# A change to a kernel

A Trainium2 kernel in raw Bass. Each change is traced through the code before it is run; then its result is given, and at the end why.

## The inputs

From the reference program:

~~~python
D_MODEL = 1024
BATCH = 1
SEQ = 1024
DEPTH = 1
CHUNK = 64
Q_BLOCK = 128
EPS = 1e-6
MAX_STREAM_OFFSET = 4096
D_RNN = D_MODEL
LRU_BLOCK_W = 256
LRU_BLOCKS = D_RNN // LRU_BLOCK_W
CONV_W = 4
LRU_C = 8.0
MLA_HEADS = 16
V_HEAD = D_MODEL // MLA_HEADS
QK_NOPE = 64
QK_ROPE = 32
QK_HEAD = QK_NOPE + QK_ROPE
Q_LORA = 768
KV_LORA = 256
ROPE_THETA = 10000.0
N_BRANCH = 2
IN_SPLITS = (D_RNN, D_RNN, Q_LORA, KV_LORA, QK_ROPE, N_BRANCH * D_MODEL)
D_IN = sum(IN_SPLITS)
N_GROUPS = 4
EXPERTS_PER_GROUP = 8
N_EXPERTS = N_GROUPS * EXPERTS_PER_GROUP
TOP_K = 2
D_EXPERT = 256
MOE_BLOCK = 128
D_MIX = D_MODEL
HG_WIDTH = D_MIX // 2
HG_HEADS = 4
HG_DK = HG_WIDTH // HG_HEADS
HG_DV = HG_WIDTH // HG_HEADS
HG_CHUNK = 64
POOL_WIDTH = D_MIX - HG_WIDTH
POOL_WINDOWS = (2, 4, 8, 16)
POOL_GROUPS = len(POOL_WINDOWS)
POOL_CG = POOL_WIDTH // POOL_GROUPS
IN_COLS = 4 * HG_WIDTH + POOL_WIDTH
N_EXPERTS_2 = 64
TOP_K_2 = 8
N_GROUP = 8
TOPK_GROUP = 4
ROUTED_SCALE = 2.5
LN_EPS = 1e-5
def setup_inputs(seed=0):
    out = dict(first_inputs(seed))
    for name, value in second_inputs(seed + 1).items():
        if name != "x":
            out[name + "_2"] = value
    return out
def setup_inputs(seed=0):
    import zlib
    import numpy as np
    out = dict(_drawn_inputs(seed))
    spreads = {}
    factors = {'lru_ba': 8.0,
     'lru_bx': 5.554,
     'q_a_g': 3.809,
     'q_norm_g': 7.464,
     'k_norm_g': 3.047,
     'router_group_b': 4.269,
     'router_expert_b': 3.017,
     'router_bias_2': 2.818}
    for name, (base, spread) in spreads.items():
        noise = np.random.default_rng([zlib.crc32(name.encode()), seed]).standard_normal(out[name].shape)
        drawn = base * np.exp(spread * noise) if base else spread * noise
        out[name] = __import__('jax').numpy.asarray(drawn.astype(out[name].dtype))
    for name, factor in factors.items():
        out[name] = (out[name] * factor).astype(out[name].dtype)
    return out
~~~

## The kernel

This version passes the check below. Parts that the changes do not touch are left out, as marked.

~~~python
from contextlib import ExitStack
import numpy as np
import concourse.bass as bass
from concourse import mybir
F32 = mybir.dt.float32
I32 = mybir.dt.int32
U32 = mybir.dt.uint32
ALU = mybir.AluOpType
ACT = mybir.ActivationFunctionType
AX = mybir.AxisListType.X
P = 128
S = 1024
D = 1024
T = S // P
C = D // P
BANK = 512
# ... lines 17 to 21 left out
HEADS, NOPE, ROPE, VH = 16, 64, 32, 64
QK = NOPE + ROPE
Q_LORA, KV_LORA = 768, 256
ROPE_THETA = 10000.0
E1, GROUPS1, K1 = 32, 4, 2
E2, GROUPS2, K2, TOPG2 = 64, 8, 8, 4
F_EXP = 256
PART = P // 2
# ... lines 30 to 38 left out
def start_at_one(eng, *sems):
    for sem in sems:
        eng.sem_inc(sem, 1)
class Steps:
    def __init__(self, eng, sem, base=0):
        self.eng, self.sem, self.base, self.n = eng, sem, base, 0
# ... lines 45 to 50 left out
def phase(nc):
    ctx = ExitStack()
    ns = Names()
    ns.ctx = ctx
# ... lines 55 to 64 left out
    ns.sb = lambda name, shape, dt=F32: ctx.enter_context(nc.sbuf_tensor(f"{name}_{n}", shape, dt))
# ... lines 66 to 74 left out
def begin(nc, A, G, gain_of, dst, mask_d, wcol, wgate):
    ph = phase(nc)
    with ph.ctx:
# ... lines 78 to 128 left out
        def _(pe):
            pe.wait_ge(loaded, 16 * len(VROW))
            pe.wait_ge(made, 4)
            nc.tensor.transpose(vps[:, 0:VROWS], vrow[:], G.ident[0:VROWS, 0:VROWS]).then_inc(vec_t, 1)
# ... lines 133 to 141 left out
        def _(a):
# ... lines 143 to 151 left out
            for to, src in ((G.qg, A["q_norm_g"]), (G.kg, A["k_norm_g"])):
                a.dma_start(to[:], src.to_broadcast([P, src.shape[1]])).then_inc(G.rows_in, 16)
# ... lines 154 to 166 left out
        def _(v):
# ... lines 168 to 181 left out
            for t in range(T):
# ... lines 183 to 190 left out
                d.tensor_scalar(diag[:, t % 2, :], G.ident[:], rstd[:, one], None, ALU.mult).then_inc(diag_ready, 1)
# ... lines 192 to 195 left out
    first, n = VROW[name]
# ... lines 197 to 209 left out
def lru(nc, A, G, spare, sum_d, y_d, wcol, wgate, w_low, ps):
    ph = phase(nc)
    B = LRU_W // P
# ... lines 213 to 217 left out
    with ph.ctx:
# ... lines 219 to 248 left out
        def _(sp):
            sp.dma_start(w_low, w_in[:, :, 2 * D:2 * D + Q_LORA + KV_LORA + ROPE]).then_inc(G.low_in, 16)
            with sp.Fori(0, NBLK - 1) as b:
                for k in range(3):
                    sp.wait_ge(group_ready, b * GROUPS + k + 1)
                    sp.dma_start(wcol[:, k], w_in[:, :, bass.ds((b + 1) * LRU_W + COL[k], LRU_W)]).then_inc(w_in_sem[k], 16)
                sp.wait_ge(group_ready, b * GROUPS + GROUPS)
                for k, src in enumerate((wa_d, wx_d)):
                    sp.dma_start(wgate[:, k], src[bass.ds(b + 1, 1)].rearrange("o p c n -> p (o c) n")).then_inc(wg_in, 16)
        @block.gpsimd
        def _(pool):
            nc.gpsimd.memset(zero[:], 0.0).then_inc(cleared, 1)
            pool.wait_ge(cleared, 1)
            for rows in spare:
                pool.dma_start(rows[S:S + P, :], zero[:, 0:rows.shape[1]]).then_inc(zero_out, 16)
# ... lines 264 to 266 left out
            pool.wait_ge(zero_out, 16 * (len(spare) + T + 1 + NB1 - S * K1 // P))
# ... lines 268 to 346 left out
        def _(v):
# ... lines 348 to 411 left out
            with v.Fori(0, NBLK) as b:
# ... lines 413 to 453 left out
                d.tensor_tensor(G.ya[:, bass.ds(b * B, B), :], hh[:], gate[:], ALU.mult).then_inc(block_done, 1)
                assert st.n == N_STEPS, st.n
def persistent(nc, ctx):
    G = Names()
    sb = lambda name, shape, dt=F32: ctx.enter_context(nc.sbuf_tensor(name, shape, dt))
    G.h = sb("h", [P, T, D])
    G.vec = sb("vec", [P, VROWS])
    G.ident = sb("ident", [P, P])
    G.ones = sb("ones", [P, P])
    G.tri = sb("tri", [P, P])
    G.iota = sb("iota", [P, P])
    G.tok = sb("tok", [P, T])
    G.qg = sb("qg", [P, QK])
    G.kg = sb("kg", [P, QK])
    G.sin = sb("sin", [P, T, ROPE // 2])
    G.cos = sb("cos", [P, T, ROPE // 2])
    G.decay = sb("decay", [P, C])
    G.posi = sb("posi", [P, T], I32)
    G.y_slot = sb("y_slot", [P, T, K1], I32)
    G.y_share = sb("y_share", [P, T, K1])
    return G
def low_rank(nc, G, pe, acc, w_low, t):
    pe.wait_ge(G.low_in, 16)
    for k in range(3):
        c0, width = k * (Q_LORA // 2), Q_LORA // 2 if k < 2 else KV_LORA + ROPE
# ... lines 479 to 482 left out
def mla_project(nc, A, G, qk_d, v_d, w_low, ps):
    ph = phase(nc)
# ... lines 485 to 487 left out
    HALF_Q = Q_LORA // 2
    KV_W = KV_LORA + ROPE
# ... lines 490 to 492 left out
    TURN = 4
    with ph.ctx:
# ... lines 495 to 503 left out
        stage = ph.sb("stage", [QK, 4, 2 * TURN, P])
# ... lines 505 to 529 left out
        def _(sp):
            sp.dma_start(w_uq[:], A["w_uq"].rearrange("l (c p) n -> p (l c) n", p=P)).then_inc(w_in1, 16)
            sp.dma_start(w_ukv[:], A["w_ukv"].rearrange("l (c p) n -> p (l c) n", p=P)).then_inc(w_in2, 16)
            for t in range(T):
                sp.wait_ge(acc_taken, number["up", t, NQ + NKV - 1] + 1)
                sp.dma_start(v_d[t * P:(t + 1) * P, :], vv[:].rearrange("p h d -> p (h d)")).then_inc(v_out, 16)
                for n in range(TURNS // 2):
                    sp.wait_ge(ht_taken, t * TURNS + 2 * n + 2)
                    s, first = divmod(n * 2 * TURN, HEADS)
                    sp.dma_start(qk_d[s, first:first + 2 * TURN, :, t * P:(t + 1) * P].rearrange("h p t -> p h t"),
                                 stage[:, n]).then_inc(st_out[n], 16)
# ... lines 541 to 544 left out
        def _(pe):
            def low_groups(t):
                for k in range(3):
# ... lines 548 to 551 left out
                    width = HALF_Q if k < 2 else KV_W
# ... lines 553 to 592 left out
            pe.sem_inc(acc_ready, 3)
# ... lines 594 to 602 left out
        def _(a):
            s = nc.scalar
            st = Steps(a, act)
            def take_low(t):
                if t:
                    a.wait_ge(tr_ready, t)
                for k in range(3):
# ... lines 610 to 616 left out
                    width = HALF_Q if k < 2 else KV_LORA
                    s.activation(low[:, c0:c0 + width], acc[:, n % 4, 0:width], ACT.Copy).then_inc(acc_taken, 1)
# ... lines 619 to 725 left out
def attention(nc, A, G, qk_d, v_d, mask_d, w_gate):
    ph = phase(nc)
# ... lines 728 to 743 left out
    with ph.ctx:
# ... lines 745 to 777 left out
        def _(sp):
            def load(head, u):
                sp.dma_start(qk[0:QK, u], qk_h[bass.ds(head, 1)].rearrange("o p s t -> p (o s) t")).then_inc(qk_in[u], 16)
            def load_values(pair, u):
                sp.dma_start(vv[:, u], v_rows[bass.ds(pair, 1)].rearrange("o p t d -> p (o t) d")).then_inc(v_in[u], 16)
# ... lines 783 to 881 left out
        def _(v):
# ... lines 883 to 887 left out
            def scale(s):
                one = slice(s % 8, s % 8 + 1)
# ... lines 890 to 914 left out
def merge(nc, A, G, rows_d, logits, w_gate):
    ph = phase(nc)
    HC = C // 2
    with ph.ctx:
# ... lines 919 to 922 left out
        W_ROUTE = GROUPS1 + E1
# ... lines 924 to 936 left out
        block = ph.ctx.enter_context(nc.Block())
# ... lines 938 to 940 left out
        def _(sp):
# ... lines 942 to 951 left out
            with nc.allow_non_contiguous_dma("small router matrices"):
                for name, n in (("router_group_w", GROUPS1), ("router_expert_w", E1)):
# ... lines 954 to 956 left out
            for t in range(T):
                sp.wait_ge(rows_ready, t + 1)
                sp.dma_start(rows_d[t * P:(t + 1) * P, 0:D], rows[:, t % 2, :]).then_inc(row_out[t % 2], 16)
# ... lines 960 to 962 left out
        def _(pe):
# ... lines 964 to 976 left out
            def turn(t):
# ... lines 978 to 980 left out
                for c in range(C):
                    last = nc.tensor.transpose(tp[:, c, :], rows[:, t % 2, c * P:(c + 1) * P], G.ident[:])
                last.then_inc(turned, 1)
            def route(t):
# ... lines 985 to 987 left out
                for kc in range(C):
                    for half in range(2):
                        at = t * P + half * PART
                        last = nc.tensor.matmul(lps[half * PART:(half + 1) * PART, t, :], G.ya[:, kc, at:at + PART],
# ... lines 992 to 1027 left out
        def _(v):
# ... lines 1029 to 1040 left out
            for t in range(T):
                v.wait_ge(o_ready, t + 1)
                d.tensor_tensor(G.x2[:, t, :], G.x2[:, t, :], ps_o[:, t % 2, :], ALU.add).then_inc(o_taken, 1)
                one = slice(t, t + 1)
# ... lines 1045 to 1064 left out
def load_head(sp, A, G, h, n):
    w_in = A["w_in_2"].rearrange("l (c p) (k h n) -> (l h) p c k n", p=P, h=HG_HEADS, n=P)
    sp.dma_start(G.w_head[:, n], w_in[bass.ds(h, 1), :, :, [1, 0, 2, 3][n], :].rearrange("o p c n -> p (o c) n")
# ... lines 1068 to 1072 left out
def take_sums(nc, A, G, y_d, rows, cols, near):
    ph = phase(nc)
    with ph.ctx:
# ... lines 1076 to 1080 left out
        block = ph.ctx.enter_context(nc.Block())
        @block.gpsimd
        def _(pool):
            for t in range(T):
                for k, (to, came) in enumerate(((near, near_in), (far, far_in))):
                    nc.gpsimd.indirect_dma_start(to[:, t, :], None, y_d, bass.IndirectOffsetOnAxis(
# ... lines 1087 to 1092 left out
        def _(pe):
            for t in range(T):
# ... lines 1095 to 1097 left out
                for c in range(C):
                    last = nc.tensor.transpose(tp[:, t % 2, c, :], rows[:, t, c * P:(c + 1) * P], G.ident[:])
# ... lines 1100 to 1117 left out
def route1(nc, A, G, lg):
    ph = phase(nc)
    PER = E1 // GROUPS1
    with ph.ctx:
        bias = ph.sb("bias", [P, GROUPS1 + E1])
# ... lines 1123 to 1134 left out
        block = ph.ctx.enter_context(nc.Block())
        @block.sync
        def _(sp):
            sp.dma_start(bias[:, 0:GROUPS1], A["router_group_b"].to_broadcast([P, GROUPS1])).then_inc(loaded, 16)
            sp.dma_start(bias[:, GROUPS1:], A["router_expert_b"].to_broadcast([P, E1])).then_inc(loaded, 16)
            for e in range(W_EARLY):
# ... lines 1141 to 1149 left out
        def _(v):
            d = nc.vector
            st = Steps(v, dve)
            W = GROUPS1 + E1
            v.wait_ge(loaded, 32)
            st(d.tensor_tensor(lg, lg, bias[:, None, :].to_broadcast([P, T, W]), ALU.add))
# ... lines 1156 to 1184 left out
            d.tensor_copy(G.e, eidx[:, :, 0:K1]).then_inc(to_sig, 1)
# ... lines 1186 to 1191 left out
            st(d.tensor_tensor(G.w, G.w, pgrp[:, :, None].to_broadcast([P, T, K1]), ALU.mult))
SH_UNITS = [(f, half) for half in range(HALF) for f in range(F_EXP // P)]
# ... lines 1194 to 1208 left out
def shared_silu(nc, G, a, n):
    f, half = SH_UNITS[n]
    a.wait_ge(G.sh_gu_ready, n + 1)
    nc.scalar.activation(G.sh_hid[:, f, half * BANK:(half + 1) * BANK], G.sh_ps[:, n % 2, 0, :], ACT.Silu
# ... lines 1213 to 1218 left out
def shared_out(nc, G, pe, t):
# ... lines 1220 to 1223 left out
    for h in range(HALF):
        for f in range(F_EXP // P):
            last = nc.tensor.matmul(out[:, h * BANK:(h + 1) * BANK], G.sh_hid[:, f, t * P:(t + 1) * P],
                                    G.sh_dn[:, f, h * BANK:(h + 1) * BANK], start=f == 0, stop=f == F_EXP // P - 1)
# ... lines 1228 to 1233 left out
def dispatch(nc, G, K, E, NB, rows_d, sum_d=None, scores=None):
    ph = phase(nc)
    with ph.ctx:
# ... lines 1237 to 1243 left out
        before = room("before", (T + 1) * E).rearrange("p (t e) -> p t e", e=E)
# ... lines 1245 to 1250 left out
        top = ph.sb("top", [P, T, 8])
        slot_f = ph.sb("slot_f", [P, T, K])
        slot = ph.sb("slot", [P, T, K], I32)
        half_i = ph.sb("half_i", [P, 2, T, K], I32)
        half_f = ph.sb("half_f", [P, 2, T, K])
        lo = room("lo", 2 * K * P).rearrange("p (s k n) -> p s k n", s=2, k=K)
        hi = room("hi", 2 * K * NB).rearrange("p (s k n) -> p s k n", s=2, k=K)
# ... lines 1258 to 1276 left out
        block = ph.ctx.enter_context(nc.Block())
        @block.sync
        def _(sp):
            if scores is None:
                for e in range(W_EARLY, W1):
                    load_expert(sp, G, e, e)
            if scores is not None:
                sp.wait_ge(dense_ready, 1)
                with nc.allow_non_contiguous_dma("weights by row"):
                    sp.dma_start(rows_d[0:S, D:D + E].rearrange("(t p) e -> p t e", p=P), dense[:]).then_inc(dense_out, 16)
# ... lines 1287 to 1292 left out
        def _(pool):
            g = nc.gpsimd
            pool.wait_ge(slots_ready, 1)
            for b in range(2):
                g.tensor_copy(G.idx[:, b:b + 1], G.slot_tok[:, b:b + 1]).then_inc(idx_ready, 1)
            pool.wait_ge(idx_ready, 2)
            if scores is not None:
# ... lines 1300 to 1306 stand in the diff
            if scores is not None:
                shared_unit(nc, G, pe, 1)
            pe.wait_ge(sums_ready, 1)
            for t in range(T):
# ... lines 1311 to 1316 left out
            for a in range(2):
                last = nc.tensor.matmul(row_ps[:, a * P:(a + 1) * P], be[:, a:a + 1], G.ident[:], start=True, stop=True)
            last.then_inc(be_row, 1)
            for t in range(T):
                pe.wait_ge(hot, t + 1)
                pe.wait_ge(scaled, t + 1)
                for k in range(K):
                    for half in range(2):
                        hs = slice(half * PART, (half + 1) * PART)
                        last = nc.tensor.matmul(tok_ps[hs], lo[:, t % 2, k, hs], hi[:, t % 2, k, :],
                                                start=t == 0 and k == 0, stop=t == T - 1 and k == K - 1)
# ... lines 1328 to 1345 left out
        def _(v):
# ... lines 1347 to 1350 left out
            st(d.tensor_scalar(side[:], G.tok[:, 0:1], float(PART), float(S + P), ALU.is_ge, ALU.mult))
# ... lines 1352 to 1354 left out
            if scores is None:
                hots = [dest, before[:, 1:, :]]
                for k in range(K):
# ... lines 1358 to 1382 left out
            st(d.tensor_scalar(cnt[:], cps, float(PART - 1), None, ALU.add))
# ... lines 1384 to 1401 left out
            st(d.scalar_tensor_tensor(out=dest[:], in0=first_b[:, None, :].to_broadcast([P, T, E]),
                                      scalar=float(PART), in1=rank, op0=ALU.mult, op1=ALU.add))
# ... lines 1404 to 1409 left out
            st(d.tensor_scalar(slot_f[:], top[:, :, 0:K], -1.0, None, ALU.add))
# ... lines 1411 to 1419 left out
            iota_b = G.iota[:, None, :].to_broadcast([P, K, P])
            iota_n = G.iota[:, None, 0:NB].to_broadcast([P, K, NB])
            for t in range(T):
# ... lines 1423 to 1426 left out
                st(d.tensor_tensor(lo[:, t % 2], half_f[:, 1, t, :, None].to_broadcast([P, K, P]), iota_b, ALU.is_equal))
                d.tensor_tensor(hi[:, t % 2], half_f[:, 0, t, :, None].to_broadcast([P, K, NB]), iota_n,
# ... lines 1429 to 1450 left out
            else:
# ... lines 1452 to 1456 left out
                for k in range(K):
                    st(d.tensor_tensor(by_slot[:, k, 0], G.w[:, :, 0], late[:, k], ALU.mult))
                    st(d.tensor_tensor(by_slot[:, k, 1], G.w[:, :, 1], late[:, 1 - k], ALU.mult))
                st.join()
# ... lines 1461 to 1467 stand in the diff
                     src[bass.ds(e, 1)].rearrange("o p n -> p (o n)")).then_inc(G.gu_in[slot], 16)
def load_down(sp, G, e, slot):
    sp.dma_start(G.w_dn[:, slot].rearrange("p c n -> p (c n)"),
                 G.wd_v[bass.ds(e, 1)].rearrange("o p n -> p (o n)")).then_inc(G.dn_in[slot], 16)
# ... lines 1472 to 1474 left out
def expert_state(nc, G, W, wg_d, wu_d, wd_d):
    FC = F_EXP // P
    G.gu_in = [nc.alloc_semaphore(f"gu_in{i}_{nc.next_id()}") for i in range(W)]
    G.dn_in = [nc.alloc_semaphore(f"dn_in{i}_{nc.next_id()}") for i in range(W)]
    G.wg_v = wg_d.rearrange("l e (p c) n -> (l e) p (c n)", c=C)
    G.wu_v = wu_d.rearrange("l e (p c) n -> (l e) p (c n)", c=C)
    G.wd_v = wd_d.rearrange("l e (p c) n -> (l e) p (c n)", c=FC)
def experts(nc, G, E, NB, W, rows_d, out_d, loaded, stage, work, by_slot=False, then=()):
    ph = phase(nc)
    FC = F_EXP // P
    with ph.ctx:
        w_gu, w_dn = G.w_gu, G.w_dn
        idx_y = ph.sb("idx_y", [P, 2], I32)
        mark_y = ph.sb("mark_y", [P, 2])
# ... lines 1489 to 1502 stand in the diff
        y_ps = ph.ps("y_ps", [P, D])
        (g_ready, d_ready, g_staged, d_staged, idx_ready, idx_y_ready, x_turned, x_ready, gu_ready,
         silu_done, hid_ready, h_turned, h_ready, y_ready, share_in, share_ready, y_taken, y_out0, y_out1) = ph.sems(
            "g_ready d_ready g_staged d_staged idx_ready idx_y_ready x_turned x_ready gu_ready "
            "silu_done hid_ready h_turned h_ready y_ready share_in share_ready y_taken y_out0 y_out1")
        x_in, y_out = G.xb_in, [y_out0, y_out1]
        PAIRS = (NB + 1) // 2
        block = ph.ctx.enter_context(nc.Block())
# ... lines 1511 to 1521 left out
        def _(sp):
            def landed_gate_up(slot, count):
                sp.wait_ge(G.gu_in[slot], count)
                sp.sem_inc(g_ready, 1)
            def landed_down(slot, count):
                sp.wait_ge(G.dn_in[slot], count)
                sp.sem_inc(d_ready, 1)
            def blocks_to(e):
                at = e - (W - 1)
                return sp.value_load(G.first[0:1, bass.ds(at, 1)], min_val=1, max_val=NB)
            def turn(j, u, first):
                e, base = j * W + (W + u), j * 32
                sp.wait_ge(gu_ready, blocks_to(e))
                load_gate_up(sp, G, e, u)
                if not first:
                    sp.wait_ge(y_ready, 1 + blocks_to(e - 1))
                    load_down(sp, G, e - 1, (u - 1) % W)
                landed_gate_up((u - 1) % W, base + (32 if u == 0 else 64))
                landed_down((u - 2) % W, j * 16 + (16 if u < 2 else 32))
            for e in range(loaded, W):
                load_expert(sp, G, e, e)
            for e in range(W - 1):
                landed_gate_up(e, 32)
                if e < W - 2:
                    landed_down(e, 16)
            rounds, rest = divmod(E - W, W)
            for u in range(W):
                turn(0, u, u == 0)
            with sp.Fori(1, rounds) as j:
                for u in range(W):
# ... lines 1552 to 1554 left out
            sp.wait_ge(y_ready, 1 + blocks_to(E - 1))
            load_down(sp, G, E - 1, (E - 1) % W)
            if then:
                sp.wait_ge(gu_ready, blocks_to(E))
            for place, row in then:
                sp.dma_start(place, row.to_broadcast([P, D])).then_inc(G.ln_in, 16)
            landed_gate_up((E - 1) % W, (E - 1) // W * 32 + 32)
            for e in (E - 2, E - 1):
                landed_down(e % W, e // W * 16 + 16)
        @block.gpsimd
        def _(pool):
            g = nc.gpsimd
            def gather(b, slot):
# ... lines 1568 to 1574 stand in the diff
                for a, to in enumerate((share, share_b)):
                    e = pool.value_load(G.blk_e[0:1, a, bass.ds(b, 1)], min_val=0, max_val=E - 1)
                    last = g.tensor_copy(to[:, slot:slot + 1], xb[:, slot, bass.ds(e + D, 1)])
                last.then_inc(share_in, 1)
            def scatter(b, slot, landed, others):
# ... lines 1580 to 1582 left out
                g.tensor_tensor(idx_y[:, slot:slot + 1], G.slot_tok[:, bass.ds(b, 1)], G.side, ALU.add).then_inc(idx_y_ready, 1)
# ... lines 1584 to 1587 left out
                g.indirect_dma_start(out_d, bass.IndirectOffsetOnAxis(ap=idx_y[:, slot:slot + 1], axis=0),
# ... lines 1589 to 1618 left out
        def _(pe):
            def turn_rows(b, slot, landed):
                pe.wait_ge(x_in[slot], landed)
                for c in range(C):
                    last = nc.tensor.transpose(x_ps[:, c, :], xb[:, slot, c:D:C], G.ident[:])
                last.then_inc(x_turned, 1)
            def step(i, slot, rounds):
                first = isinstance(i, int) and i == 0
                e = pe.value_load(G.blk_e[0:1, 0, bass.ds(i, 1)], min_val=0, max_val=E - 1)
                pe.wait_ge(g_ready, e + 1)
                pe.wait_ge(g_staged, i + 1)
# ... lines 1630 to 1647 stand in the diff
                pe.wait_ge(d_ready, e + 1)
                pe.wait_ge(d_staged, i)
                pe.wait_ge(h_ready, i)
                pe.wait_ge(y_taken, 1 + i - 1)
                ws = e % W
                for h in range(D // BANK):
                    cs = slice(h * BANK, (h + 1) * BANK)
                    for c in range(FC):
                        nc.tensor.matmul(y_ps[0:PART, cs], hid_t[:, c, 0:PART],
                                         w_dn[:, bass.ds(ws, 1), c, cs].rearrange("p o n -> p (o n)"),
                                         start=c == 0, stop=c == FC - 1)
                        last = nc.tensor.matmul(y_ps[PART:P, cs], hid_t[:, c, PART:P], st_dn[:, c, cs],
                                                start=c == 0, stop=c == FC - 1)
                last.then_inc(y_ready, 1)
            start_at_one(pe, y_ready)
            turn_rows(0, 0, 16)
# ... lines 1664 to 1680 stand in the diff
                        a.wait_ge(y_out[1 - slot], rounds)
                    if by_slot:
                        s.activation(y[:, 1 - slot, :], y_ps[:], ACT.Copy).then_inc(y_taken, 1)
                        a.wait_ge(y_taken, 1 + i)
                        to = out_d[i * P - P:i * P, :] if isinstance(i, int) else out_d[bass.ds(i * P - P, P), :]
                        a.dma_start(to, y[:, 1 - slot, :]).then_inc(y_out[1 - slot], 16)
                    else:
                        a.wait_ge(share_ready, i)
                        s.activation(y[:, 1 - slot, :], y_ps[:], ACT.Copy,
                                     scale=share[:, 1 - slot:2 - slot]).then_inc(y_taken, 1)
            start_at_one(a, y_taken)
            steps(a, step)
        @block.vector
        def _(v):
            d = nc.vector
            def stage_gate_up(b, slot):
                e = v.value_load(G.blk_e[0:1, 1, bass.ds(b, 1)], min_val=0, max_val=E - 1)
                v.wait_ge(g_ready, e + 1)
                if not (isinstance(b, int) and b < 2):
                    v.wait_ge(gu_ready, b - 1)
                d.tensor_copy(st_gu[:, slot].rearrange("p g c n -> p (g c n)"),
                              w_gu[:, bass.ds(e % W, 1)].rearrange("p o g c n -> p (o g c n)")).then_inc(g_staged, 1)
            def stage_down(b):
                e = v.value_load(G.blk_e[0:1, 1, bass.ds(b, 1)], min_val=0, max_val=E - 1)
                v.wait_ge(d_ready, e + 1)
                v.wait_ge(y_ready, b + 1)
# ... lines 1707 to 1718 stand in the diff
                stage_down(i)
# ... lines 1720 to 1729 stand in the diff
    G.w2 = w[:]
    G.w = w[:].rearrange("p (t k) -> p t k", k=K)
    G.side = sb(f"moe_side{E}", [P, 1], I32)[:]
    G.m = sb(f"moe_m{E}", [P, T, E])[:]
# ... lines 1734 to 1740 stand in the diff
    G.used = sb(f"moe_used{E}", [1, 1], I32)[:]
def hgrn(nc, A, G):
    ph = phase(nc)
    LEVELS = P.bit_length() - 1
# ... lines 1745 to 1752 left out
    flat = G.w_gu[:, 0:3].rearrange("p w i c n -> p (w i c n)")
# ... lines 1754 to 1757 left out
    with ph.ctx:
# ... lines 1759 to 1770 left out
        mask_h = ph.sb("mask_h", [P, LEVELS, PART])
        sm = ph.sb("sm", [P, LEVELS, PART])
# ... lines 1773 to 1784 left out
        block = ph.ctx.enter_context(nc.Block())
# ... lines 1786 to 1823 left out
        def _(pe):
            def turn_out(done):
                pe.wait_ge(o_done, done)
                for t in range(T):
                    last = nc.tensor.transpose(u_ps[:, t, :], o[:, t, :], G.ident[:])
                last.then_inc(turned, 1)
            def project(h, n, parts=range(4 * HALF)):
                if 0 in parts:
                    pe.wait_ge(w_in_sem[n], h * 16 + 16)
                    if not (isinstance(h, int) and h == 0 and n == 0):
# ... lines 1834 to 1849 left out
            def scores(h, t):
                cs = slice(t * P, (t + 1) * P)
# ... lines 1852 to 1856 left out
                for n, lev in enumerate([*range(LEVELS - 1), LEVELS]):
                    kk, qq = (qk[:, lev, cs], qk[:, lev, cs]) if lev < LEVELS else (k[:, cs], q[:, cs])
                    for half in range(2):
                        hs = slice(half * PART, (half + 1) * PART)
                        nc.tensor.matmul(big[hs, 1, to + n * PART:to + (n + 1) * PART], kk[:, hs], qq[:, hs],
                                         start=True, stop=True)
                wide = qk[:, LEVELS - 1, cs]
                nc.tensor.matmul(big[0:PART, 1, to + LEVELS * PART:to + N * PART], wide[:, 0:PART], wide[:, PART:P],
                                 start=True, stop=True).then_inc(sc_ps, 1)
            def head(h):
# ... lines 1867 to 1872 left out
                for g in range(2):
                    pe.wait_ge(o_taken, 1 + h * 2)
                    for t in range(g * HT, min((g + 1) * HT, T - 1)):
                        last = nc.tensor.transpose(ko_ps[:, t, :], kd[:, t * P:(t + 1) * P], G.ident[:])
# ... lines 1877 to 1903 left out
        def _(a):
# ... lines 1905 to 1908 left out
            with a.Fori(0, H) as h:
# ... lines 1910 to 1919 left out
                s.activation(q[:], big[:, 1], ACT.Silu).then_inc(proj_taken, 1)
# ... lines 1921 to 1929 left out
                s.activation(gate[:].rearrange("p t n -> p (t n)"), big[:, 1], ACT.Silu).then_inc(proj_taken, 1)
                for g in range(2):
                    a.wait_ge(kt_ready, h * 2 + (g + 1))
                    ts = slice(g * HT, min((g + 1) * HT, T - 1))
                    s.activation(kd_t[:, ts, :], ko_ps[:, ts, :], ACT.Copy).then_inc(kt_taken, 1)
                for g in range(2):
                    a.wait_ge(o_ready, h * T + (g + 1) * HT)
                    ts = slice(g * HT, (g + 1) * HT)
# ... lines 1938 to 1943 left out
        def _(v):
# ... lines 1945 to 1954 left out
            for half in range(2):
                hs = slice(half * PART, (half + 1) * PART)
                hv(d.tensor_copy(mask_h[hs, 0:LEVELS - 1], mask[hs, 0:LEVELS - 1, hs]))
                hv(d.tensor_copy(mask_h[hs, LEVELS - 1], mask[hs, LEVELS, hs]))
            hv(d.memset(sc[PART:P, :, 0:PART], 0.0))
            hv.join()
            v.wait_ge(gain_in, 16)
            def take_out(head, done):
                v.wait_ge(turned, done)
                d.tensor_copy(G.mix[:, bass.ds(head, 1), :].rearrange("p o t -> p (o t)"),
                              u_ps[:].rearrange("p t n -> p (t n)")).then_inc(turn_taken, 1)
            with v.Fori(0, H) as h:
# ... lines 1967 to 1969 left out
                d.tensor_scalar(e[:], k[:], lb1_col[:, bass.ds(h, 1)], lb_col[:, bass.ds(h, 1)], ALU.mult,
# ... lines 1971 to 1991 left out
                for lev in range(LEVELS):
# ... lines 1993 to 1995 left out
                    for by, sl in ((k, slice(0, half)), (q, slice(half, 2 * half))):
# ... lines 1997 to 2001 left out
                for t in range(T):
# ... lines 2003 to 2008 left out
                    d.tensor_copy(sc[0:PART, t % 2, PART:P], big[0:PART, 1, to + LEVELS * PART:to + N * PART]
                                  ).then_inc(wide_taken, 1)
                    d.tensor_tensor(sm[:].rearrange("p n t -> p (n t)"), big[:, 1, to:to + LEVELS * PART],
# ... lines 2012 to 2021 left out
                    d.tensor_reduce(sc[0:PART, t % 2, 0:PART], sm[0:PART].rearrange("p n t -> p t n"), AX,
                                    ALU.add).then_inc(low_ready, 1)
                    d.tensor_reduce(sc[PART:P, t % 2, PART:P], sm[PART:P].rearrange("p n t -> p t n"), AX,
                                    ALU.add).then_inc(sc_ready, 1)
                v.wait_ge(proj_taken, 1 + h * 4 + 4)
                st(d.tensor_tensor(gate[:], gate[:], gain[:, bass.ds(h * P, P)].unsqueeze(1).to_broadcast([P, T, P]), ALU.mult))
# ... lines 2028 to 2039 left out
def pooling(nc, A, G, w_out):
    ph = phase(nc)
# ... lines 2042 to 2044 left out
    with ph.ctx:
# ... lines 2046 to 2054 left out
        block = ph.ctx.enter_context(nc.Block())
# ... lines 2056 to 2059 left out
        def _(pe):
            def mix(g):
# ... lines 2062 to 2066 left out
                for half in range(HALF):
                    hs = slice(half * BANK, (half + 1) * BANK)
                    last = nc.tensor.matmul(p_ps[:, g % 2, hs], G.w_pool[:, g, :], mean[:, g % 2, hs], start=True, stop=True)
                last.then_inc(p_ready, 1)
            for g in range(1, GR):
# ... lines 2072 to 2074 left out
                for half in range(HALF):
                    hs = slice(half * BANK, (half + 1) * BANK)
# ... lines 2077 to 2121 left out
def mix_out(nc, A, G, rows_d, logits, w_out):
    ph = phase(nc)
    with ph.ctx:
        w_route = ph.sb("w_route", [P, C, E2])
# ... lines 2126 to 2133 left out
        lps = ph.ps("lps", [P, T, E2])
# ... lines 2135 to 2138 left out
        block = ph.ctx.enter_context(nc.Block())
        @block.sync
        def _(sp):
# ... lines 2142 to 2145 left out
            for t in range(T):
                sp.wait_ge(rows_ready, t + 1)
                sp.dma_start(rows_d[t * P:(t + 1) * P, 0:D], G.h[:, t, :]).then_inc(stored, 16)
            sp.wait_ge(stored, 16 * T)
        @block.tensor
        def _(pe):
            def turn(t):
# ... lines 2153 to 2155 left out
                for c in range(C):
                    last = nc.tensor.transpose(tp[:, c, :], G.h[:, t, c * P:(c + 1) * P], G.ident[:])
                last.then_inc(turned, 1)
            def route(t):
# ... lines 2160 to 2162 left out
                for kc in range(C):
                    for half in range(2):
                        at = t * P + half * PART
                        last = nc.tensor.matmul(lps[half * PART:(half + 1) * PART, t, :], G.u[:, kc, at:at + PART],
# ... lines 2167 to 2199 left out
        def _(v):
# ... lines 2201 to 2206 left out
            for t in range(T):
                x, one = G.h[:, t, :], slice(t, t + 1)
# ... lines 2209 to 2228 left out
def final_norm(nc, G, ln, other, sum_d, out_d):
    ph = phase(nc)
    FIRST = 4
    gain, bias = ln[:, 0], ln[:, 1]
    with ph.ctx:
# ... lines 2234 to 2241 left out
        block = ph.ctx.enter_context(nc.Block())
# ... lines 2243 to 2276 left out
        def _(v):
# ... lines 2278 to 2289 left out
            for t in range(T):
                x, one = G.h[:, t, :], slice(t, t + 1)
# ... lines 2292 to 2306 left out
def route2(nc, A, G, scores):
    ph = phase(nc)
    PER = E2 // GROUPS2
    with ph.ctx:
        bias = ph.sb("bias", [P, E2])
        sel = ph.sb("sel", [P, T, E2])
        rest = ph.sb("rest", [P, T, E2])
# ... lines 2314 to 2322 left out
        block = ph.ctx.enter_context(nc.Block())
        @block.sync
        def _(sp):
            sp.dma_start(bias[:], A["router_bias_2"].to_broadcast([P, E2])).then_inc(loaded, 16)
            for e in range(W_EARLY):
# ... lines 2328 to 2336 left out
        def _(v):
# ... lines 2338 to 2341 left out
            st(d.tensor_tensor(sel[:], scores, bias[:, None, :].to_broadcast([P, T, E2]), ALU.add))
# ... lines 2343 to 2377 left out
def program(nc, A, out):
    dram = lambda name, shape: nc.dram_tensor(name, shape, F32, kind="Internal").ap()
# ... lines 2380 to 2384 left out
    rows2_d = dram("token_rows_2", [S + P, D + E2])
    sum_d = dram("token_sums", [2 * (S + P), D])
    FC = F_EXP // P
    with ExitStack() as ctx:
        G = persistent(nc, ctx)
        first = G.h
        second = ctx.enter_context(nc.sbuf_tensor("second", [P, T, D], F32))
        G.u, G.ya = second, first
        G.x_in = [nc.alloc_semaphore(f"x_in{t}") for t in range(T)]
        (G.rows_in, G.lru_wg, G.low_in, G.low_ready) = [
            nc.alloc_semaphore(name) for name in ("rows_in", "lru_wg", "low_in", "low_ready")]
        G.lru_w = [nc.alloc_semaphore(f"lru_w{k}") for k in range(3)]
        with ExitStack() as both:
            w_low = both.enter_context(nc.sbuf_tensor("w_low", [P, C, Q_LORA + KV_LORA + ROPE], F32))
            with ExitStack() as front:
                wcol = front.enter_context(nc.sbuf_tensor("wcol", [P, 3, C, LRU_W], F32))
                wgate = front.enter_context(nc.sbuf_tensor("wgate", [P, 2, LRU_W // P, LRU_W], F32))
                begin(nc, A, G, vec(G, "norm_mix_g"), G.u, mask_d, wcol, wgate)
                banks = both.enter_context(nc.psum_tensor("front", [P, 2, LRU_W // P, S], F32))
# ... lines 2404 to 2410 stand in the diff
                G.yb = yb
                G.x2 = second[:]
                G.gate_in = [nc.alloc_semaphore(f"gate_in{i}") for i in range(2)]
                with nc.sbuf_tensor("w_gate", [P, 2, C, D // 4], F32) as w_gate:
                    attention(nc, A, G, qk_d, v_d, mask_d, w_gate)
                    merge(nc, A, G, rows1_d, logits[:], w_gate)
            G.w_gu = moe.enter_context(nc.sbuf_tensor("w_gu_1", [P, W1, 2, C, F_EXP], F32))
            G.w_dn = moe.enter_context(nc.sbuf_tensor("w_dn_1", [P, W1, FC, D], F32))
# ... lines 2419 to 2425 stand in the diff
            G.w_dn = moe.enter_context(nc.sbuf_tensor("w_dn_2", [P, W2, FC, D], F32))
            G.w_gu = moe.enter_context(nc.sbuf_tensor("w_gu_2", [P, W2, 2, C, F_EXP], F32))
            G.mix = G.w_dn[:].rearrange("p w f d -> p (w f d)").rearrange("p (c s) -> p c s", s=S)
            G.w_head = G.w_gu[:, 3].rearrange("p i c n -> p (i c n)").rearrange("p (k c n) -> p k c n", c=C, n=P)
            G.w_head_in = [nc.alloc_semaphore(f"w_head_in{n}") for n in range(4)]
            G.w_pool = G.w_gu[:, 2].rearrange("p i c n -> p (i c n)")[:, 3 * S:3 * S + POOL_W]
            G.w_pool = G.w_pool.rearrange("p (g d) -> p g d", d=P)
            G.w_pool_in, G.proj = [nc.alloc_semaphore(name) for name in ("w_pool_in", "proj")]
            take_sums(nc, A, G, y1_d, G.h, G.u, G.w_dn[:].rearrange("p w f d -> p (w f) d"))
            with nc.psum_tensor("proj_ps", [P, 2, S], F32) as G.proj_ps:
                hgrn(nc, A, G)
# ... lines 2437 to 2443 stand in the diff
            G.sh_hid = G.w_gu[:, 2, 1].rearrange("p c n -> p (c n)").rearrange("p (f s) -> p f s", s=S)
            (G.sh_in, G.sh_gu_ready, G.sh_silu_done, G.sh_hid_ready, G.sh_out_ready, G.sh_added) = [
                nc.alloc_semaphore(name) for name in
                ("sh_in", "sh_gu_ready", "sh_silu_done", "sh_hid_ready", "sh_out_ready", "sh_added")]
            mix_out(nc, A, G, rows2_d, scores[:], w_out)
            with nc.psum_tensor("sh_ps", [P, 2, 2, BANK], F32) as G.sh_ps:
                route2(nc, A, G, scores[:])
                dispatch(nc, G, K2, E2, NB2, rows2_d, sum_d, scores[:])
            ln = G.w_gu[:, E2 % W2, 0].rearrange("p c n -> p (c n)").rearrange("p (i d) -> p i d", d=D)
            G.ln_in = nc.alloc_semaphore("ln_in")
            experts(nc, G, E2, NB2, W2, rows2_d, sum_d, W_EARLY, first[:], second[:], then=[
                    (ln[:, 0], A["ln2_g_2"]), (ln[:, 1], A["ln2_b_2"])])
            final_norm(nc, G, ln, first, sum_d, out.rearrange("b s d -> (b s) d"))
def kernel(**inputs):
# ... lines 2458 to 2461 left out
    for name, value in inputs.items():
        a = np.ascontiguousarray(value)
        arrays[f"in_{name}_dram"] = a
        aps[name] = nc.dram_tensor(f"in_{name}_dram", a.shape, mybir.dt.from_np(a.dtype), kind="ExternalInput").ap()
# ... lines 2466 to 2468 left out
~~~

## The check

Each version is built for the chip and then run in the instruction-level simulator with its race detector on. The run must end, and the outputs must be finite and agree with the reference within bounds. A version can fail by a data race, a semaphore race, a deadlock, NaN or inf, wrong values, a read of memory that it has not written, or a refusal by the build. The simulator fills memory that was never written with NaN and refuses most reads of bytes that still belong to an earlier tile. The race detector takes semaphore waits and drains, with what follows from them, as order. Queue order serves between TensorE's matmuls and transposes, except in the row-tile case below; on another engine it does not order a compute instruction's write after an earlier compute instruction's read, whatever the distance. It also counts as data races, when nothing orders them, two engines on one PSUM bank and 32-partition quadrant, reads included; two matmuls from different row tiles of one tiling mode into one bank and quadrant; and two Pool instructions in which different Q7 cores both read or both write the same 16 partitions, the cores being counted from each operand's start partition. A wait on an engine's compute instruction covers its earlier compute instructions. Most reads of SBUF or PSUM bytes last written under another tensor's name are refused, padding included.

## Change 1, to the kernel above

~~~diff
--- before.py
+++ after.py
@@ -1300,7 +1300,7 @@
                 pool.wait_ge(dense_out, 16)
             g.tensor_tensor(G.mark[:], G.tok[:, 0:2], G.tok[:, 0:2], ALU.add).then_inc(idx_ready, 1)
             for b in range(2):
-                g.indirect_dma_start(G.xb[:, b, 0:rows_d.shape[1]], None, rows_d, bass.IndirectOffsetOnAxis(
+                g.indirect_dma_start(G.xb[:, b, :], None, rows_d, bass.IndirectOffsetOnAxis(
                     ap=G.idx[:, b:b + 1], axis=0)).then_inc(G.xb_in[b], 16)
         @block.tensor
         def _(pe):
@@ -1461,7 +1461,7 @@
                 for k in range(K):
                     st(d.tensor_tensor(G.y_share[:, :, k], by_slot[:, k, 0], by_slot[:, k, 1], ALU.add))
                 st.join()
-W1, W2, W_EARLY = 4, 4, 2
+W1, W2, W_EARLY = 5, 4, 2
 def load_gate_up(sp, G, e, slot):
     for i, src in enumerate((G.wg_v, G.wu_v)):
         sp.dma_start(G.w_gu[:, slot, i].rearrange("p c n -> p (c n)"),
@@ -1489,14 +1489,14 @@
         share = ph.sb("share", [P, 2])
         share_b = ph.sb("share_b", [P, 2])
         xb, idx, mark = G.xb, G.idx, G.mark
-        act_g = ph.sb("act_g", [P, 2, F_EXP])
-        hid = ph.sb("hid", [P, 2, F_EXP])
+        act_g = ph.sb("act_g", [P, F_EXP])
+        hid = ph.sb("hid", [P, F_EXP])
         hid_t = ph.sb("hid_t", [P, FC, P])
         st_gu = stage.rearrange("p t d -> p (t d)").rearrange("p (s g c n) -> p s g c n", s=2, g=2, c=C)
         work = work.rearrange("p t d -> p (t d)")
         st_dn = work[:, 0:FC * D].rearrange("p (c n) -> p c n", c=FC)
-        x_t = work[:, 2 * D:4 * D].rearrange("p (s c n) -> p s c n", s=2, c=C)
-        y = work[:, 4 * D:6 * D].rearrange("p (s n) -> p s n", s=2)
+        y = work[:, 2 * D:4 * D].rearrange("p (s n) -> p s n", s=2)
+        x_t = work[:, 4 * D:5 * D].rearrange("p (c n) -> p c n", c=C)
         x_ps = ph.ps("x_ps", [P, C, P])
         gu_ps = ph.ps("gu_ps", [P, 2, 2, F_EXP])
         h_ps = ph.ps("h_ps", [P, BANK // P, P])[:, 0:FC, :]
@@ -1568,7 +1568,7 @@
                 g.tensor_copy(idx[:, slot:slot + 1], G.slot_tok[:, bass.ds(b, 1)]).then_inc(idx_ready, 1)
                 pool.wait_ge(idx_ready, 2 * b - 3)
                 g.tensor_tensor(mark[:, slot:slot + 1], G.tok[:, 0:1], G.tok[:, 0:1], ALU.add).then_inc(idx_ready, 1)
-                g.indirect_dma_start(xb[:, slot, 0:rows_d.shape[1]], None, rows_d, bass.IndirectOffsetOnAxis(
+                g.indirect_dma_start(xb[:, slot, :], None, rows_d, bass.IndirectOffsetOnAxis(
                     ap=idx[:, slot:slot + 1], axis=0)).then_inc(x_in[slot], 16)
             def keep_share(b, slot, landed):
                 pool.wait_ge(x_in[slot], landed)
@@ -1630,18 +1630,21 @@
                 pe.wait_ge(x_ready, i + 1)
                 ws = e % W
                 for c in range(C):
-                    nc.tensor.matmul(gu_ps[0:PART, slot], x_t[:, slot, c, 0:PART],
+                    nc.tensor.matmul(gu_ps[0:PART, slot], x_t[:, c, 0:PART],
                                      w_gu[:, bass.ds(ws, 1), :, c, :].rearrange("p o g n -> p (o g) n"),
                                      start=c == 0, stop=c == C - 1)
-                    last = nc.tensor.matmul(gu_ps[PART:P, slot], x_t[:, slot, c, PART:P], st_gu[:, slot, :, c, :],
+                    last = nc.tensor.matmul(gu_ps[PART:P, slot], x_t[:, c, PART:P], st_gu[:, slot, :, c, :],
                                             start=c == 0, stop=c == C - 1)
                 last.then_inc(gu_ready, 1)
+                if not first:
+                    turn_hidden(i)
                 turn_rows(i + 1, 1 - slot, 16 if first else rounds + 32)
                 if not first:
                     finish(i)
-                pe.wait_ge(hid_ready, i + 1)
+            def turn_hidden(i):
+                pe.wait_ge(hid_ready, i)
                 for c in range(FC):
-                    last = nc.tensor.transpose(h_ps[:, c, :], hid[:, slot, c::FC], G.ident[:])
+                    last = nc.tensor.transpose(h_ps[:, c, :], hid[:, c::FC], G.ident[:])
                 last.then_inc(h_turned, 1)
             def finish(i):
                 e = pe.value_load(G.blk_e[0:1, 0, bass.ds(i - 1, 1)], min_val=0, max_val=E - 1)
@@ -1664,17 +1667,18 @@
             n = steps(pe, step, True)
             pe.wait_ge(gu_ready, n)
             pe.sem_inc(gu_ready, 1)
+            turn_hidden(n)
             pe.wait_ge(x_turned, n + 1)
             pe.sem_inc(x_turned, 1)
             finish(n)
-            pe.wait_ge(y_ready, n + 1)
-            pe.sem_inc(h_turned, 1)
         @block.scalar
         def _(a):
             s = nc.scalar
             def step(i, slot, rounds):
                 a.wait_ge(gu_ready, i + 1)
-                s.activation(act_g[:, slot, :], gu_ps[:, slot, 0, :], ACT.Silu).then_inc(silu_done, 1)
+                if not (isinstance(i, int) and i == 0):
+                    a.wait_ge(hid_ready, i)
+                s.activation(act_g[:], gu_ps[:, slot, 0, :], ACT.Silu).then_inc(silu_done, 1)
                 if not (isinstance(i, int) and i == 0):
                     a.wait_ge(y_ready, 1 + i)
                     if not (isinstance(i, int) and i <= 2):
@@ -1707,12 +1711,13 @@
                 d.tensor_copy(st_dn.rearrange("p c n -> p (c n)"),
                               w_dn[:, bass.ds(e % W, 1)].rearrange("p o c n -> p (o c n)")).then_inc(d_staged, 1)
             def step(i, slot, rounds):
+                if not (isinstance(i, int) and i == 0):
+                    v.wait_ge(h_turned, i)
+                    d.tensor_copy(hid_t[:], h_ps).then_inc(h_ready, 1)
                 v.wait_ge(silu_done, i + 1)
-                d.tensor_tensor(hid[:, slot, :], act_g[:, slot, :], gu_ps[:, slot, 1, :], ALU.mult).then_inc(hid_ready, 1)
+                d.tensor_tensor(hid[:], act_g[:], gu_ps[:, slot, 1, :], ALU.mult).then_inc(hid_ready, 1)
                 v.wait_ge(x_turned, i + 2)
-                d.tensor_copy(x_t[:, 1 - slot], x_ps[:]).then_inc(x_ready, 1)
-                v.wait_ge(h_turned, i + 1)
-                d.tensor_copy(hid_t[:], h_ps).then_inc(h_ready, 1)
+                d.tensor_copy(x_t, x_ps[:]).then_inc(x_ready, 1)
                 if not by_slot:
                     v.wait_ge(share_in, i + 1)
                     d.tensor_copy(share[PART:P, slot:slot + 1], share_b[PART:P, slot:slot + 1]).then_inc(share_ready, 1)
@@ -1720,10 +1725,10 @@
                 stage_gate_up(i + 2, slot)
             stage_gate_up(0, 0)
             v.wait_ge(x_turned, 1)
-            d.tensor_copy(x_t[:, 0], x_ps[:]).then_inc(x_ready, 1)
+            d.tensor_copy(x_t, x_ps[:]).then_inc(x_ready, 1)
             stage_gate_up(1, 1)
             steps(v, step)
-def moe_state(nc, ctx, G, K, E):
+def moe_state(nc, ctx, G, K, E, width):
     sb = lambda name, shape, dt=F32: ctx.enter_context(nc.sbuf_tensor(name, shape, dt))
     G.e = sb(f"moe_e{E}", [P, T, K])[:]
     w = sb(f"moe_w{E}", [P, T * K])
@@ -1734,7 +1739,7 @@
     G.slot_tok = sb(f"moe_slot_tok{E}", [P, P + 4], I32)[:]
     G.blk_e = sb(f"moe_blk_e{E}", [1, 2, P + 2], I32)[:]
     G.first = sb(f"moe_first{E}", [1, E], I32)[:]
-    G.xb = sb(f"moe_xb{E}", [P, 2, D + E])
+    G.xb = sb(f"moe_xb{E}", [P, 2, width])
     G.idx = sb(f"moe_idx{E}", [P, 2], I32)
     G.mark = sb(f"moe_mark{E}", [P, 2])
     G.xb_in = [nc.alloc_semaphore(f"xb_in{i}_{E}") for i in range(2)]
@@ -2404,7 +2409,7 @@
                 lru(nc, A, G, (rows1_d, rows2_d, sum_d), sum_d, y1_d, wcol, wgate, w_low[:], banks)
             mla_project(nc, A, G, qk_d, v_d, w_low[:], banks)
         with ExitStack() as moe:
-            moe_state(nc, moe, G, K1, E1)
+            moe_state(nc, moe, G, K1, E1, D)
             expert_state(nc, G, W1, A["w_gate"], A["w_up"], A["w_down"])
             logits = moe.enter_context(nc.sbuf_tensor("logits_1", [P, T, GROUPS1 + E1], F32))
             with nc.sbuf_tensor("yb", [P, C, S], F32) as yb:
@@ -2419,7 +2424,7 @@
             G.h, G.u = second, first
             route1(nc, A, G, logits[:])
             dispatch(nc, G, K1, E1, NB1, rows1_d)
-            with nc.sbuf_tensor("work_1", [P, 6, D], F32) as work:
+            with nc.sbuf_tensor("work_1", [P, 5, D], F32) as work:
                 experts(nc, G, E1, NB1, W1, rows1_d, y1_d, W1, first[:], work[:], by_slot=True)
         with ExitStack() as moe:
             expert_state(nc, G, W2, A["w_gate_2"], A["w_up_2"], A["w_down_2"])
@@ -2437,7 +2442,7 @@
                 w_out = G.w_gu[:, 0:W_EARLY].rearrange("p w i c n -> p (w i c n)").rearrange("p (c n) -> p c n", n=D)
                 G.w_out_in = nc.alloc_semaphore("w_out_in")
                 pooling(nc, A, G, w_out)
-            moe_state(nc, moe, G, K2, E2)
+            moe_state(nc, moe, G, K2, E2, D + E2)
             scores = moe.enter_context(nc.sbuf_tensor("logits_2", [P, T, E2], F32))
             G.sh_gu = G.w_gu[:, 3]
             G.sh_dn = G.w_gu[:, 2, 0].rearrange("p c n -> p (c n)").rearrange("p (f d) -> p f d", d=D)
~~~

### Trace

1. The hunks, in order.
- Dispatch gather: target becomes `G.xb[:, b, :]`, full width.
- `W1` goes 4 to 5: expert slots, `gu_in`/`dn_in` and `e % W` in the first MoE.
- `act_g` and `hid` lose their slot dimension. `y` moves to work 2D:4D, and `x_t` becomes one buffer at 4D:5D.
- In-loop gather: full width.
- PE: `x_t` without slot. `turn_hidden(i)` now sits after block i's gate/up matmuls and turns block i-1. The tail gains `turn_hidden(n)` and loses a `y_ready` wait and a fake `h_turned` increment.
- ACT: new wait `hid_ready >= i` before the silu.
- DVE: the `hid_t` copy moves to the top of the step with wait `h_turned >= i`; `x_t` is single.
- `moe_state` takes `width`: D, or D+E2. `work_1` shrinks from 6 to 5 rows of D.

2. Gather width. `rows2_d` is `[S + P, D + E2]` and the second `xb` is D+E2 = 1088, equal. The first `xb` is 1024. The declaration of `rows1_d` is left out; merge writes only `0:D`. The share read at `e + D` concerns the share path, and the by-slot path in ACT has no share scale. The `keep_share` call is left out. If it ran in the first MoE it would need columns past D, which merge does not write there. The printed lines raise no mismatch.

3. `x_t` with one buffer. Could DVE overwrite it under block i's matmuls? DVE step i does `v.wait_ge(x_turned, i + 2)`. That increment is on the last transpose of `turn_rows(i+1)`, issued after block i's matmuls. The Trainium skill's TensorE page says MATMULs complete in program order, so they are done. Block i+1 waits `x_ready >= i+2`. For i=0: initial copy gives x_ready 1, block 0 runs, turn_rows(1) gives x_turned 2, the copy gives x_ready 2. `x_ps` is rewritten in step i only after `x_ready >= i+1`. Closed.

4. `hid`, `h_ps` and `hid_t`. DVE step i writes `hid` after waiting `h_turned >= i`, which covers the transposes of the previous hid. PE's `turn_hidden(i)` waits `hid_ready >= i`, from DVE step i-1. `h_ps` is rewritten by `turn_hidden(i)`, and `finish(i-1)` had already waited `h_ready >= i-1`. `hid_t` is rewritten in DVE step i. `finish(i-1)` must have read it, and `stage_down(i-1)` waited `y_ready >= i`, its value after `finish(i-1)`, since the count starts at one. For i=1, nothing has read `hid_t` yet. Closed.

5. `act_g` and `gu_ps`. ACT step i writes `act_g` after `hid_ready >= i`, so DVE's read for i-1 is over. `gu_ps[:, slot]` is one 2 KiB bank. DVE reads its second half only after `silu_done >= i+1`, so ACT and DVE do not meet there. PE rewrites it at block i+2, and in step i+1 `turn_hidden(i+1)` waited `hid_ready >= i+1`, which covers both readers. Closed, although the old `hid_ready` wait of the same step is gone.

6. Deadlock, middle trip i=5. PE needs g_staged 6 (DVE step 3) and x_ready 6 (DVE step 4). It gives gu_ready 6, takes hid_ready 5 from DVE step 4, and gives h_turned 5. DVE step 5 gives h_ready 5. ACT has hid_ready 5, so silu_done 6 follows. PE turns rows for x_turned 7, and `finish(5)` needs d_staged 5 (DVE step 4), h_ready 5 and y_taken 5 (ACT step 4). It gives y_ready 6, which ACT step 5 and `stage_down(5)` want. No cycle.

7. Tail. PE blocks end with gu_ready n, then a fake n+1. `turn_hidden(n)` takes hid_ready n and gives h_turned n. ACT and DVE run step n: DVE waits h_turned n, so the old fake n+1 is not needed. x_turned reaches n+2 through the increment. `finish(n)` takes h_ready n from the top of DVE step n and gives y_ready n+1, wanted by ACT and `stage_down(n)`. The fake hid write follows h_turned n, so the real transposes are safe. The removed `y_ready` wait guarded `hid_t`, and no `hid_t` write follows step n's first copy. Closed.

8. Five slots. `divmod(27, 5)` is (5, 2), where four slots gave (7, 0); the remainder code is in the left-out lines 1552 to 1554. With j=5, u=0 (expert 30): gate/up slot 4 wants 160+32=192, and experts 4, 9, 14, 19, 24, 29 are six loads of 32 = 192. Down slot 3 wants 96, six loads for 28. u=1 (expert 31): slot 0 wants 224, seven loads. The end wants slot 1 at 6*32+32 = 224, and downs for 30 and 31 at 112, seven loads each. Dispatch loads 2, 3, 4 through `range(W_EARLY, W1)`, and `loaded` is W1. Slot u is reused after `first[e-4]`, the end of expert e-5's blocks. The waits look one expert further back than with four slots, so they hold back less. Whether `e % 5` in a register lowers as `e % 4` did is builder behaviour not printed.

9. Work layout. st_dn uses 0:2D, y 2D:4D, x_t 4D:5D; five rows suffice. In the second MoE `second` has eight rows. Disjoint.

10. Space in the first `experts`, bytes per partition. h and second 65,536. Small persistent tensors 4,064 plus vec, at most about 512. moe_state about 11,064 (xb 8,192, m 1,024, blk_e 1,040, slot_tok 528, the rest small). logits_1 1,152. w_gu_1 5*16,384 = 81,920. w_dn_1 5*8,192 = 40,960. work_1 20,480. Phase tensors 3,104. Sum about 228,800. Active SRAM is 224 KiB = 229,376, so it fits by about 0.6 KB. The Trainium skill's SBUF page gives about 208 KiB = 212,992 after the descriptor scratch, which this sum exceeds by about 15.8 KB. Before the change the sum was about 210,600, under either limit. Is the scratch reserved in this build? The set-up lines of `kernel` are left out, so the limit is not fixed by the print. The freed 4,096 + 2,048 + 256 bytes are just what one 24,576-byte slot needs under 224 KiB, and far from enough under 208 KiB.

11. Correction to step 10: small tensors may be padded to alignment, adding a few hundred bytes. That eats most of the 0.6 KB without clearly passing it; a smaller vec returns some.

12. Weighing. Every ordering in the new pipeline closes. The riskiest new access is the `hid` overwrite, closed by `v.wait_ge(h_turned, i)`. The one open fault is a refusal for space, which depends on whether the scratch is reserved. The trimming fits the full 224 KiB closely, so the forecast is a pass, with refusal as the main alternative.

Verdict before the run: it passes the check (chance of passing: 68 in 100).

### Result

The version was refused by the build.

~~~text
AssertionError: ran out of SBUF while allocating tensor work_1 (dt.float32[128, 5, 1024]); need 20480B, have 7584B (base=221760, top=229344)
  line 2472, in kernel: program(nc, aps, out)
  line 2427, in program: with nc.sbuf_tensor("work_1", [P, 5, D], F32) as work:
~~~

## Trying a fix

Step 10 named this as the case of a reserved scratch. At `work_1`, 20480B is needed and 7584B is free between 221760 and 229344; the phase's 3,104 bytes follow, so about 16,000 are missing. One `st_gu` buffer, freeing 16,384, keeps `W1` at five.

~~~diff
--- before.py
+++ after.py
@@ -1493,9 +1493,10 @@
         hid = ph.sb("hid", [P, F_EXP])
         hid_t = ph.sb("hid_t", [P, FC, P])
-        st_gu = stage.rearrange("p t d -> p (t d)").rearrange("p (s g c n) -> p s g c n", s=2, g=2, c=C)
+        stage = stage.rearrange("p t d -> p (t d)")
+        st_gu = stage[:, 0:4 * D].rearrange("p (g c n) -> p g c n", g=2, c=C)
+        st_dn = stage[:, 4 * D:6 * D].rearrange("p (c n) -> p c n", c=FC)
+        y = stage[:, 6 * D:8 * D].rearrange("p (s n) -> p s n", s=2)
         work = work.rearrange("p t d -> p (t d)")
-        st_dn = work[:, 0:FC * D].rearrange("p (c n) -> p c n", c=FC)
-        y = work[:, 2 * D:4 * D].rearrange("p (s n) -> p s n", s=2)
-        x_t = work[:, 4 * D:5 * D].rearrange("p (c n) -> p c n", c=C)
+        x_t = work[:, 0:D].rearrange("p (c n) -> p c n", c=C)
         x_ps = ph.ps("x_ps", [P, C, P])
         gu_ps = ph.ps("gu_ps", [P, 2, 2, F_EXP])
@@ -1634,5 +1635,5 @@
                                      w_gu[:, bass.ds(ws, 1), :, c, :].rearrange("p o g n -> p (o g) n"),
                                      start=c == 0, stop=c == C - 1)
-                    last = nc.tensor.matmul(gu_ps[PART:P, slot], x_t[:, c, PART:P], st_gu[:, slot, :, c, :],
+                    last = nc.tensor.matmul(gu_ps[PART:P, slot], x_t[:, c, PART:P], st_gu[:, :, c, :],
                                             start=c == 0, stop=c == C - 1)
                 last.then_inc(gu_ready, 1)
@@ -1698,10 +1699,10 @@
         def _(v):
             d = nc.vector
-            def stage_gate_up(b, slot):
+            def stage_gate_up(b):
                 e = v.value_load(G.blk_e[0:1, 1, bass.ds(b, 1)], min_val=0, max_val=E - 1)
                 v.wait_ge(g_ready, e + 1)
-                if not (isinstance(b, int) and b < 2):
-                    v.wait_ge(gu_ready, b - 1)
-                d.tensor_copy(st_gu[:, slot].rearrange("p g c n -> p (g c n)"),
+                if not (isinstance(b, int) and b == 0):
+                    v.wait_ge(gu_ready, b)
+                d.tensor_copy(st_gu.rearrange("p g c n -> p (g c n)"),
                               w_gu[:, bass.ds(e % W, 1)].rearrange("p o g c n -> p (o g c n)")).then_inc(g_staged, 1)
             def stage_down(b):
@@ -1723,9 +1724,8 @@
                     d.tensor_copy(share[PART:P, slot:slot + 1], share_b[PART:P, slot:slot + 1]).then_inc(share_ready, 1)
                 stage_down(i)
-                stage_gate_up(i + 2, slot)
-            stage_gate_up(0, 0)
+                stage_gate_up(i + 1)
+            stage_gate_up(0)
             v.wait_ge(x_turned, 1)
             d.tensor_copy(x_t, x_ps[:]).then_inc(x_ready, 1)
-            stage_gate_up(1, 1)
             steps(v, step)
 def moe_state(nc, ctx, G, K, E, width):
@@ -2425,5 +2425,5 @@
             route1(nc, A, G, logits[:])
             dispatch(nc, G, K1, E1, NB1, rows1_d)
-            with nc.sbuf_tensor("work_1", [P, 5, D], F32) as work:
+            with nc.sbuf_tensor("work_1", [P, 1, D], F32) as work:
                 experts(nc, G, E1, NB1, W1, rows1_d, y1_d, W1, first[:], work[:], by_slot=True)
         with ExitStack() as moe:
~~~

`work_1` now ends at 225,856, and the phase adds 3,104 bytes before padding, so a few hundred stay free below 229344. Staging block i+1 waits for `gu_ready >= i+1`, which covers the matmuls that read the single buffer; block i+1 then waits for `g_staged`. At step n the wait is again n+1, which the tail supplies. The main risks are unprinted allocations and the five-slot remainder, now exercised for the first time. A pass is likely. Chance of passing: 80 in 100.

The patched version failed with a data race.

~~~text
RaceCondition: Single-core race (core 0)
WRITE(work_1) without proper synchronization with prior op WRITE(work_1) which is DVE instruction #1209, but this WRITE is only synchronized with DVE instructions through #1208.
Prior Instruction I-9464 : DVE TensorCopy wait:S[x_turned_7812]>=R[DVE_tmp_9461] out=[dt.float32@work_1_set:[[1024, 128], [1, 1024]]] in=[dt.float32@x_ps_7812_set:[[1024, 128], [1, 1024]]]  update:S[x_ready_7812]++1
Current Instruction I-9536 : DVE TensorCopy wait:S[x_turned_7812]>=R[DVE_tmp_9533] out=[dt.float32@work_1_set:[[1024, 128], [1, 1024]]] in=[dt.float32@x_ps_7812_set:[[1024, 128], [1, 1024]]]  update:S[x_ready_7812]++1
~~~

### A second try, on top of the first

The first try cured the space fault; the build now succeeds, and a race shows that it had hidden. Both writes are the DVE copy `d.tensor_copy(x_t, x_ps[:])`. In a real step, the PE reaches the transposes for `x_turned` only after `pe.wait_ge(x_ready, i + 1)`, which orders the copies. In step n, `x_turned` reaches n+2 by the tail's `pe.sem_inc(x_turned, 1)`, after only `pe.wait_ge(x_turned, n + 1)`; the copy of step n-1, giving `x_ready` n+1, is not covered. The change's single `x_t` made both copies hit the same bytes. The first try's single `st_gu` has the same slip: the tail's `gu_ready` increment does not follow `g_staged` n+1. The repair makes each tail increment follow that last real copy, so the PE waits for both counts.

~~~diff
--- before.py
+++ after.py
@@ -1668,7 +1668,9 @@
             n = steps(pe, step, True)
             pe.wait_ge(gu_ready, n)
+            pe.wait_ge(g_staged, n + 1)
             pe.sem_inc(gu_ready, 1)
             turn_hidden(n)
             pe.wait_ge(x_turned, n + 1)
+            pe.wait_ge(x_ready, n + 1)
             pe.sem_inc(x_turned, 1)
             finish(n)
~~~

DVE step n-1 supplies `x_ready` n+1 and `g_staged` n+1 from `finish(n - 1)` and earlier events, so neither new wait depends on the tail. Step n's two writes then follow the previous ones, and later counts come only after the waits. `hid`, `hid_t`, `act_g` and `st_dn` already have such chains through the tail. Left-out step code and the untested second MoE keep some risk, but a pass is likely. Chance of passing: 84 in 100.

The patched version passed the check.

The run confirms that the build finds room and both tail waits together suffice; neither wait ran alone, and the patched version was not run on a chip. The patch cures both faults for the check and keeps five slots, but gives up staging gate/up two blocks ahead. "after only" is wrong: `turn_hidden(n)` also waits for `hid_ready` n, which step n-1 gives before its `x_t` copy. "has the same slip" holds for the increment but leaves no race on `st_gu`: `finish(n)` waits for `h_ready` n, which DVE gives after that last staging copy, and `stage_down(n)` waits for the resulting `y_ready` n+1 before the next staging copy. By the printed lines the wait for `x_ready` n+1 alone closes the reported race. The printed lines show no other place to mend.

## Why change 1 failed

The allocator's limit decides. The printed tensors below `work_1` add up to about 205,208 B, and the base stands 16,552 B higher: likely the 16 KiB descriptor scratch of the Trainium skill's SBUF page, plus rounding. Before the change, by the same count, about 2,100 B were spare.

Second rule: two DVE writes of the same bytes need a wait chain or an explicit drain between them, and an added increment orders just what the PE waited for or drained before it. Two `x_t` slots had kept neighbouring copies apart.

On a chip. The build refuses this version, so no program exists and nothing reaches a chip.

The trace in hindsight. Step 10 went wrong. It set its sum against 212,992 B, found it about 15.8 KB over, and then treated the limit as open: "the limit is not fixed by the print". The Trainium skill's SBUF page gives about 208 KiB usable on trn2 after the scratch, and growth of 18,176 B on about 210,600 B decides the case under that figure. Step 12 rested the pass on the trimming fitting "the full 224 KiB closely".

Step 10 also says the freed bytes "are just what one 24,576-byte slot needs under 224 KiB". They are 6,400 B, and cover the slot only with the roughly 18,800 B that its earlier sum leaves under a limit this build does not grant. Step 11 weighed a few hundred bytes of padding while the 16 KiB stood undecided.

The first try's run also contradicts the closing of the orderings. Step 3 checks the `x_t` copy against the matmuls of real blocks but not against the previous copy in the tail. Step 7 notes that "x_turned reaches n+2 through the increment", does not ask whether that increment follows `x_ready` n+1, and writes "Closed". Step 12 repeats that every ordering closes. The run of the patched version does not contradict the slot counts of step 8.

To carry over. When a change adds a weight slot, add up the live tensors per partition and set the sum against 224 KiB less the 16 KiB scratch. Compare the bytes freed with the bytes added as two numbers. When two buffers become one, check each write against the previous write too, in the tail as well, where an added increment stands in for a real one.
